# A change to a kernel

A Trainium2 kernel in Tile. Each change is traced through the code before it is run; then its result is given, and at the end why.

## The inputs

From the reference program:

~~~python
D_MODEL = 2048
BATCH = 1
SEQ = 256
DEPTH = 1
HEAD_DIM = 128
MOBA_HEADS = D_MODEL // (2 * HEAD_DIM)
MOBA_BLOCK = 256
MOBA_TOPK = 3
MOBA_Q_CHUNK = 64
DIFF_HEADS = D_MODEL // (4 * HEAD_DIM)
DIFF_V_DIM = 2 * HEAD_DIM
DIFF_Q_BLOCK = 128
ROT_DIM = HEAD_DIM // 4
ROPE_THETA = 500000.0
D_FF = 4 * D_MODEL
PLE_DIM = 256
NORM_EPS = 1e-6
MOBA_WIDTH = MOBA_HEADS * HEAD_DIM
DIFF_QK_WIDTH = DIFF_HEADS * 2 * HEAD_DIM
DIFF_V_WIDTH = DIFF_HEADS * DIFF_V_DIM
IN_WIDTH = 3 * MOBA_WIDTH + 2 * DIFF_QK_WIDTH + DIFF_V_WIDTH + 2 * D_MODEL
kernel_name = "hybrid_moba_diffattn_gated_block"
F32 = jnp.float32
_drawn_inputs = setup_inputs
def setup_inputs(seed: int = 0) -> dict:
    key = jax.random.key(seed)
    ks = jax.random.split(key, 24)
    n = lambda k_, shape, s: jax.random.normal(k_, shape, F32) * s
    gain = lambda k_, dim: 1.0 + 0.02 * jax.random.normal(k_, (DEPTH, dim), F32)
    return {
        "x": n(ks[0], (BATCH, SEQ, D_MODEL), 1.0),
        "p": n(ks[1], (DEPTH, BATCH, SEQ, PLE_DIM), 1.0),
        "w_in": n(ks[2], (DEPTH, D_MODEL, IN_WIDTH), D_MODEL ** -0.5),
        "w_br_moba": n(ks[3], (DEPTH, MOBA_WIDTH, D_MODEL), MOBA_WIDTH ** -0.5),
        "w_br_diff": n(ks[4], (DEPTH, DIFF_V_WIDTH, D_MODEL), DIFF_V_WIDTH ** -0.5),
        "w_out": n(ks[5], (DEPTH, D_MODEL, D_MODEL), D_MODEL ** -0.5),
        "lambda_q1": n(ks[6], (DEPTH, HEAD_DIM), 0.1),
        "lambda_k1": n(ks[7], (DEPTH, HEAD_DIM), 0.1),
        "lambda_q2": n(ks[8], (DEPTH, HEAD_DIM), 0.1),
        "lambda_k2": n(ks[9], (DEPTH, HEAD_DIM), 0.1),
        "diff_subln_g": gain(ks[10], DIFF_V_DIM),
        "g_mix_pre": gain(ks[11], D_MODEL),
        "g_mix_post": gain(ks[12], D_MODEL),
        "w_up": n(ks[13], (DEPTH, D_MODEL, D_FF), D_MODEL ** -0.5),
        "w_down": n(ks[14], (DEPTH, D_FF, D_MODEL), D_FF ** -0.5),
        "g_mlp_pre": gain(ks[15], D_MODEL),
        "g_mlp_post": gain(ks[16], D_MODEL),
        "w_ple_proj": n(ks[17], (DEPTH, PLE_DIM, D_MODEL), PLE_DIM ** -0.5),
        "w_ple_gate": n(ks[18], (DEPTH, D_MODEL, D_MODEL), D_MODEL ** -0.5),
        "g_ple_pre": gain(ks[19], D_MODEL),
        "g_ple_post": gain(ks[20], D_MODEL),
    }
def setup_inputs(seed=0):
    import zlib
    import numpy as np
    out = dict(_drawn_inputs(seed))
    spreads = {}
    factors = {'diff_subln_g': 4.232,
     'g_mix_post': 4.345,
     'g_mlp_pre': 13.602,
     'g_mlp_post': 19.779,
     'g_ple_pre': 34.001,
     'g_ple_post': 26.587}
    for name, (base, spread) in spreads.items():
        noise = np.random.default_rng([zlib.crc32(name.encode()), seed]).standard_normal(out[name].shape)
        drawn = base * np.exp(spread * noise) if base else spread * noise
        out[name] = __import__('jax').numpy.asarray(drawn.astype(out[name].dtype))
    for name, factor in factors.items():
        out[name] = (out[name] * factor).astype(out[name].dtype)
    return out
~~~

## The kernel

This version passes the check below.

~~~python
import math
from collections import deque
from contextlib import ExitStack
import numpy as np
import concourse.bass as bass
import concourse.tile as tile
from concourse import mybir
from concourse._compat import with_exitstack
F32 = mybir.dt.float32
F32R = mybir.dt.float32r
I32 = mybir.dt.int32
AF = mybir.ActivationFunctionType
ALU = mybir.AluOpType
AX = mybir.AxisListType
PSUM = bass.MemoryType.PSUM
P = 128
T = 256
D = 2048
NT = D // P
DFF = 8192
PLE = 256
HD = 128
ROT = 32
HALF = 16
THETA = 500000.0
EPS = 1e-6
CW = 512
KT = 2
LAMBDA_INIT = 0.8 - 0.6 * math.exp(-0.3 * 0)
SCALE = HD ** -0.5
NEG = -3.0e38
NB = 7
NRAW = 4
AHEAD = 5
WAIT = (4, 6)
POOLN = (2, 1, 2, 1, 2, 1, 2, 1)
C_ID = 0
C_MASK = 128
C_COS = 384
C_SIN = 448
C_END = 512
def shape_constants():
    c = np.zeros((P, C_END), np.float32)
    c[:, C_ID:C_ID + P] = np.eye(P, dtype=np.float32)
    i = np.arange(P)
    c[:, C_MASK + P:C_MASK + 2 * P] = np.where(i[None, :] <= i[:, None], np.float32(0), np.float32(NEG))
    inv = np.float32(1.0) / np.power(np.float32(THETA), np.arange(HALF, dtype=np.float32) * np.float32(2.0) / np.float32(ROT))
    ang = np.arange(T, dtype=np.float32)[:, None] * inv.astype(np.float32)[None, :]
    cos, sin = np.cos(ang).astype(np.float32), np.sin(ang).astype(np.float32)
    for m in range(2):
        r = slice(m * P, (m + 1) * P)
        c[:, C_COS + m * ROT:C_COS + (m + 1) * ROT] = np.concatenate([cos[r], cos[r]], 1)
        c[:, C_SIN + m * ROT:C_SIN + (m + 1) * ROT] = np.concatenate([-sin[r], sin[r]], 1)
    return c
class Chunk:
    def __init__(self, w, kts, col, src, lead=0, trail=0):
        self.w, self.kts, self.col, self.src = w, kts, col, src
        self.post = self.hook = self.ahead = None
        self.pool = {}
        self.fine = len(kts) == 2
        n = len(kts) // KT
        self.subs = [kts[i * KT:(i + 1) * KT] for i in range(n)]
        both = [(s, m) for s in range(lead, n - trail) for m in range(2)]
        self.order = [(s, 0) for s in range(lead)] + [(s, 1) for s in range(lead)] + both
        self.order += [(s, m) for m in range(2) for s in range(n - trail, n)]
@with_exitstack
def tile_hybrid_block(ctx: ExitStack, tc: tile.TileContext, a, out: bass.AP):
    nc = tc.nc
    pe, act, dve = nc.tensor, nc.scalar, nc.vector
    x_d = a["x"][0]
    p_d = a["p"][0, 0]
    w_in, w_bm, w_bd, w_out = a["w_in"][0], a["w_br_moba"][0], a["w_br_diff"][0], a["w_out"][0]
    w_up, w_down, w_pp, w_pg = a["w_up"][0], a["w_down"][0], a["w_ple_proj"][0], a["w_ple_gate"][0]
    cst = ctx.enter_context(tc.tile_pool(name="cst", bufs=1))
    wp = ctx.enter_context(tc.tile_pool(name="wp", bufs=1))
    tp = ctx.enter_context(tc.tile_pool(name="tp", bufs=1))
    sm = ctx.enter_context(tc.tile_pool(name="sm", bufs=4))
    ps = ctx.enter_context(tc.tile_pool(name="ps", bufs=1, space=PSUM))
    ctx.enter_context(tc.manual_schedule())
    def aux(name):
        return ps.tile([P, 512], F32, name=name, tag="aux", bufs=4)
    con = cst.tile([P, C_END], F32, name="con")
    ident = con[:, C_ID:C_ID + P]
    mask = con[:, C_MASK:C_MASK + 2 * P]
    gT = [cst.tile([P, NT], F32, name=f"gT{i}") for i in range(3)]
    gr = [cst.tile([NT, P], F32, name=f"gr{i}") for i in range(3)]
    lamv = cst.tile([P, 4, HD], F32, name="lamv")
    gsub = cst.tile([P, 2 * HD], F32, name="gsub")
    lam = cst.tile([P, 1], F32, name="lam")
    nc.sync.dma_start(con[:, 0:P], a["consts"][:, 0:P])
    nc.sync.dma_start(gr[0], a["g_mix_pre"][0].rearrange("(k p) -> k p", p=P))
    def load_small():
        for i, g in ((1, "g_mlp_pre"), (2, "g_ple_pre")):
            nc.sync.dma_start(gr[i], a[g][0].rearrange("(k p) -> k p", p=P))
        nc.sync.dma_start(con[:, P:C_END], a["consts"][:, P:C_END])
        for i, n in enumerate(("lambda_q1", "lambda_k1", "lambda_q2", "lambda_k2")):
            nc.sync.dma_start(lamv[:, i, :], a[n][0:1, :].to_broadcast([P, HD]))
        nc.sync.dma_start(gsub, a["diff_subln_g"][0:1, :].to_broadcast([P, 2 * HD]))
    def setup_gain(i):
        g_ps = aux("g_ps")
        pe.transpose(g_ps[:, 0:NT], gr[i], ident[0:NT, 0:NT])
        dve.tensor_copy(gT[i], g_ps[:, 0:NT])
    def setup_lambda():
        lp = sm.tile([P, 2, HD], F32, name="lp", bufs=1)
        lv = lamv.rearrange("p (a b) d -> p a b d", b=2)
        dve.tensor_mul(lp, lv[:, :, 0, :], lv[:, :, 1, :])
        ls = sm.tile([P, 2], F32, name="ls", bufs=1)
        dve.tensor_reduce(ls, lp, AX.X, ALU.add)
        le = sm.tile([P, 2], F32, name="le", bufs=1)
        act.activation(le, ls, AF.Exp)
        nl = sm.tile([P, 1], F32, name="nl", bufs=1)
        dve.tensor_sub(nl, le[:, 1:2], le[:, 0:1])
        dve.tensor_scalar(lam, nl, -LAMBDA_INIT, None, op0=ALU.add)
        dve.tensor_scalar(gsub, gsub, 1.0 - LAMBDA_INIT, None, op0=ALU.mult)
    def rstd(ss, n, out_ap, tag):
        w = ss.shape[-1]
        v = sm.tile([P, w], F32, name="v", tag=f"v{tag}", bufs=2)
        dve.tensor_scalar(v, ss, 1.0 / n, EPS, op0=ALU.mult, op1=ALU.add)
        yi = sm.tile([P, w], I32, name="yi", tag=f"yi{tag}", bufs=2)
        dve.tensor_scalar(yi, v.bitcast(I32), 1, None, op0=ALU.logical_shift_right)
        y = sm.tile([P, w], F32, name="y", tag=f"y{tag}", bufs=2)
        dve.tensor_scalar(y.bitcast(I32), yi, -1.0, 1597463007.0, op0=ALU.mult, op1=ALU.add)
        dve.tensor_scalar(v, v, -0.5, None, op0=ALU.mult)
        t = sm.tile([P, w], F32, name="t", tag=f"t{tag}", bufs=2)
        for i in range(3):
            if w == 1:
                dve.tensor_scalar(t, v, y, y, op0=ALU.mult, op1=ALU.mult)
            else:
                dve.tensor_mul(t, y, y)
                dve.tensor_mul(t, t, v)
            dve.scalar_tensor_tensor(out_ap if i == 2 else y, t, 1.5, y, op0=ALU.add, op1=ALU.mult)
    class Tbuf:
        def __init__(self, tag, name):
            self.t = [tp.tile([P, 4, 2, T], F32R, name=f"{name}{i}", tag=tag, bufs=4) for i in range(4)]
            self.hi = [t[:, :, 0, :] for t in self.t]
            self.lo = [t[:, :, 1, :] for t in self.t]
        def get(self, kt, m):
            g, j = divmod(kt, 4)
            s = slice(m * P, (m + 1) * P)
            return self.hi[g][:, j, s], self.lo[g][:, j, s]
        def both(self, kt):
            return self.t[kt // 4][:, kt % 4].rearrange("p a t -> p (a t)")
    def split(hi, lo, src):
        act.activation(hi, src, AF.Copy)
        dve.tensor_sub(lo, src, hi.bitcast(F32))
    def turn(src):
        t_ps = aux("t_ps")
        for j in range(4):
            pe.transpose(t_ps[:, j * P:(j + 1) * P], src[:, j * P:(j + 1) * P], ident)
        return t_ps.rearrange("p (j t) -> p j t", j=4)
    def turned(t_ps, dst, kg, m, gain=None):
        s = slice(m * P, (m + 1) * P)
        if gain is not None:
            ug = sm.tile([P, 4, P], F32, name="ug", tag="w2", bufs=4)
            dve.tensor_mul(ug, t_ps, gT[gain][:, 4 * kg:4 * kg + 4].unsqueeze(2).to_broadcast([P, 4, P]))
            t_ps = ug
        split(dst.hi[kg][:, :, s], dst.lo[kg][:, :, s], t_ps)
    chunks = []
    todo = []
    conv = {}
    state = {"conv": 0, "used": 0}
    tasks = deque()
    def convert(i):
        c, s = todo[i]
        kts = c.subs[s]
        n = len(kts)
        raw = wp.tile([P, KT, CW], F32, name="raw", tag="raw", bufs=NRAW)
        k0 = kts[0] * P
        nc.sync.dma_start(raw[:, :n, :], c.w[k0:k0 + n * P, c.col:c.col + CW].rearrange("(k p) c -> p k c", p=P))
        hi = wp.tile([P, KT, CW], F32R, name="whi", tag="whi", bufs=NB)
        lo = wp.tile([P, KT, CW], F32R, name="wlo", tag="wlo", bufs=NB)
        np_ = c.pool.get(s, 0)
        cuts = [slice(j, j + 1) for j in range(n)] if i < 2 else [slice(0, n)]
        for j in cuts:
            act.activation(hi[:, j], raw[:, j], AF.Copy)
        for j in cuts if np_ in (0, n) else [slice(0, np_), slice(np_, n)]:
            eng = nc.gpsimd if j.start < np_ else dve
            eng.tensor_sub(lo[:, j], raw[:, j], hi[:, j].bitcast(F32))
        conv[i] = (hi, lo)
    def ensure(i):
        last = min(i, state["used"] + NB - 1, len(todo) - 1)
        while state["conv"] <= last:
            convert(state["conv"])
            state["conv"] += 1
    def tick():
        for t in list(tasks):
            if next(t, "end") == "end":
                tasks.remove(t)
    def finish(t):
        if t in tasks:
            for _ in t:
                pass
            tasks.remove(t)
    def start(t):
        tasks.append(t)
        return t
    def plan(cs):
        for c in cs:
            c.base = len(todo)
            todo.extend((c, s) for s in range(len(c.subs)))
    def run(c):
        n = len(c.subs)
        acc = [ps.tile([P, CW], F32, name=f"acc{m}", tag="acc", bufs=4) for m in range(2)]
        left = {s: 2 for s in range(n)}
        done = [0, 0]
        for s, m in c.order:
            i = c.base + s
            ensure(i + (c.ahead(s) if c.ahead else AHEAD))
            if c.hook:
                c.hook(s, m)
            hi, lo = conv[i]
            for j, kt in enumerate(c.subs[s]):
                ah, al = c.src.get(kt, m)
                first = done[m] == 0
                done[m] += 1
                last = done[m] == len(c.kts)
                pe.matmul(acc[m], lhsT=ah, rhs=hi[:, j, :], start=first, stop=False)
                pe.matmul(acc[m], lhsT=ah, rhs=lo[:, j, :], start=False, stop=False)
                pe.matmul(acc[m], lhsT=al, rhs=hi[:, j, :], start=False, stop=last)
            left[s] -= 1
            if left[s] == 0:
                del conv[i]
                state["used"] = max(state["used"], i + 1)
            if done[m] == len(c.kts) and c.post:
                c.post(m, acc[m])
            if m == 1 or left[s] or c.fine:
                tick()
    def run_t(c):
        n = len(c.subs)
        acc = [ps.tile([P, 2, T], F32, name=f"acct{q}", tag="acc", bufs=4) for q in range(4)]
        groups = [[0, 1]] + [[i] for i in range(2, n - 2)] + [[n - 2, n - 1]]
        for ss in groups:
            ensure(c.base + ss[0] + AHEAD)
            for q in range(4):
                ws = slice(q * P, (q + 1) * P)
                for s in ss:
                    hi, lo = conv[c.base + s]
                    for j, kt in enumerate(c.subs[s]):
                        mv = c.src.both(kt)
                        first, last = kt == c.kts[0], kt == c.kts[-1]
                        pe.matmul(acc[q].rearrange("p a t -> p (a t)"), lhsT=hi[:, j, ws], rhs=mv, start=first, stop=False)
                        pe.matmul(acc[q][:, 0], lhsT=lo[:, j, ws], rhs=mv[:, 0:T], start=False, stop=last)
                    if q == 3:
                        del conv[c.base + s]
                        state["used"] = c.base + s + 1
                if ss[-1] == n - 1:
                    c.post(q, acc[q])
            for s in ss:
                tick()
    ph1 = ctx.enter_context(ExitStack())
    gp = ph1.enter_context(tc.tile_pool(name="gp", bufs=1))
    ph2 = ph1.enter_context(ExitStack())
    at = ph2.enter_context(tc.tile_pool(name="at", bufs=1))
    uT = Tbuf("A", "u")
    oT = Tbuf("B", "o")
    x_sb = [gp.tile([P, 2, 2, CW], F32, name=f"x{i}", tag="xg", bufs=2) for i in range(2)]
    rs1 = cst.tile([P, 2], F32, name="rs1")
    qT, kT, V = {}, {}, {}
    def post_qk(u, store, name):
        st = at.tile([P, 2, CW], F32, name="st", tag="st", bufs=2)
        def rope():
            r = st.rearrange("p m (h d) -> p m h d", d=HD)
            t1 = at.tile([P, 2, 4, ROT], F32, name="t1", tag="t1", bufs=1)
            t2 = at.tile([P, 2, 4, ROT], F32, name="t2", tag="t2", bufs=1)
            cs = con[:, C_COS:C_COS + 2 * ROT].rearrange("p (m d) -> p m d", m=2).unsqueeze(2)
            sn = con[:, C_SIN:C_SIN + 2 * ROT].rearrange("p (m d) -> p m d", m=2).unsqueeze(2)
            dve.tensor_mul(t1, r[:, :, :, 0:ROT], cs.to_broadcast([P, 2, 4, ROT]))
            dve.tensor_mul(t2[:, :, :, 0:HALF], r[:, :, :, HALF:ROT], sn[:, :, :, 0:HALF].to_broadcast([P, 2, 4, HALF]))
            dve.tensor_mul(t2[:, :, :, HALF:ROT], r[:, :, :, 0:HALF], sn[:, :, :, HALF:ROT].to_broadcast([P, 2, 4, HALF]))
            dve.tensor_add(r[:, :, :, 0:ROT], t1, t2)
            for _ in range(5 if (u, name) == (0, "qT") else 2):
                yield
            dst = at.tile([P, 4, T], F32, name=name, tag=name, bufs=1)
            store[u] = dst
            for m in range(2):
                t_ps = aux("qk_ps")
                for h in range(4):
                    pe.transpose(t_ps[:, h * P:(h + 1) * P], st[:, m, h * HD:(h + 1) * HD], ident)
                yield
                act.activation(dst[:, :, m * P:(m + 1) * P], t_ps.rearrange("p (h t) -> p h t", h=4), AF.Copy)
        def post(m, acc):
            act.activation(st[:, m, :], acc, AF.Copy, scale=rs1[:, m:m + 1])
            if m == 1:
                start(rope())
        return post
    def post_v(u):
        V[u] = at.tile([P, 2, CW], F32, name="V", tag="V", bufs=1)
        def post(m, acc):
            act.activation(V[u][:, m, :], acc, AF.Copy, scale=rs1[:, m:m + 1])
            if m == 1:
                start(attention(u))
        return post
    def attention(u):
        diff = u >= 2
        for _ in range(3):
            yield
        q, k, v = qT[u], kT[u], V[u]
        sums = sm.tile([P, 3, 4], F32, name="sums", tag="sums", bufs=2)
        S = []
        for g in range(3):
            heads = range(4) if g == 0 else range(2 * g - 2, 2 * g)
            n, w = (4, P) if g == 0 else (2, T)
            m = min(g, 1)
            s_ps = aux("s_ps").rearrange("p (h k) -> p h k", h=n)
            for j, h in enumerate(heads):
                pe.matmul(s_ps[:, j, :], lhsT=q[:, h, m * P:(m + 1) * P], rhs=k[:, h, 0:w], start=True, stop=True)
            yield
            sb = at.tile([P, n, w], F32, name=f"S{g}", tag=f"S{g}", bufs=1)
            S.append(sb)
            dve.tensor_add(sb, s_ps, mask[:, T - w:T].unsqueeze(1).to_broadcast([P, n, w]))
            mx = sm.tile([P, 4], F32, name="mx", tag="mx", bufs=2)
            dve.tensor_reduce(mx[:, :n], sb, AX.X, ALU.max)
            nb = sm.tile([P, 4], F32, name="nb", tag="nb", bufs=2)
            dve.tensor_scalar(nb[:, :n], mx[:, :n], -SCALE, None, op0=ALU.mult)
            yield
            for j in range(n):
                act.activation(sb[:, j, :], sb[:, j, :], AF.Exp, bias=nb[:, j:j + 1], scale=SCALE,
                               accum_out=sums[:, g, j:j + 1])
                if j == n // 2 - 1:
                    yield
        yield
        rec = sm.tile([P, 3, 4], F32, name="rec", tag="rec", bufs=2)
        for g in range(3):
            n, w = (4, P) if g == 0 else (2, T)
            dve.reciprocal(rec[:, g, :n], sums[:, g, :n])
            if diff:
                dve.tensor_scalar(rec[:, g, 1:n:2], rec[:, g, 1:n:2], lam, None, op0=ALU.mult)
            dve.tensor_mul(S[g], S[g], rec[:, g, :n].unsqueeze(2).to_broadcast([P, n, w]))
            if diff:
                pr = S[g].rearrange("p (h c) k -> p h c k", c=2)
                dve.tensor_add(pr[:, :, 0, :], pr[:, :, 0, :], pr[:, :, 1, :])
            yield
        yield
        PT = at.tile([P, 4, 3, P], F32, name="PT", tag="PT", bufs=1)
        if diff:
            b0, b1 = aux("p_ps"), aux("p_ps")
            for h in range(2):
                pe.transpose(b0[:, h * P:(h + 1) * P], S[0][:, 2 * h, :], ident)
            for h in range(2):
                for kb in range(2):
                    pe.transpose(b1[:, (2 * h + kb) * P:(2 * h + kb + 1) * P], S[h + 1][:, 0, kb * P:(kb + 1) * P], ident)
            yield
            act.activation(PT[:, 0:2, 0, :], b0[:, 0:2 * P].rearrange("p (h t) -> p h t", h=2), AF.Copy)
            dve.tensor_copy(PT[:, 0:2, 1:3, :], b1.rearrange("p (h b t) -> p h b t", h=2, b=2))
        else:
            b0 = aux("p_ps")
            for h in range(4):
                pe.transpose(b0[:, h * P:(h + 1) * P], S[0][:, h, :], ident)
            yield
            act.activation(PT[:, :, 0, :], b0.rearrange("p (h t) -> p h t", h=4), AF.Copy)
            for g in (1, 2):
                b1 = aux("p_ps")
                for h in range(2):
                    for kb in range(2):
                        pe.transpose(b1[:, (2 * h + kb) * P:(2 * h + kb + 1) * P], S[g][:, h, kb * P:(kb + 1) * P], ident)
                yield
                dve.tensor_copy(PT[:, 2 * g - 2:2 * g, 1:3, :], b1.rearrange("p (h b t) -> p h b t", h=2, b=2))
        yield
        yield
        if not diff:
            for g in range(2):
                o_ps = aux("o_ps").rearrange("p (h t) -> p h t", h=2)
                for j in range(2):
                    h = 2 * g + j
                    pe.matmul(o_ps[:, j, :], lhsT=v[:, 0, h * HD:(h + 1) * HD],
                              rhs=PT[:, h, 0:2, :].rearrange("p b t -> p (b t)"), start=True, stop=False)
                    pe.matmul(o_ps[:, j, P:T], lhsT=v[:, 1, h * HD:(h + 1) * HD], rhs=PT[:, h, 2, :], start=False, stop=True)
                yield
                split(oT.hi[u][:, 2 * g:2 * g + 2, :], oT.lo[u][:, 2 * g:2 * g + 2, :], o_ps)
            return
        ssd = sm.tile([P, 4], F32, name="ssd", tag="ssd", bufs=1)
        o_ps = []
        ob = at.tile([P, 2, 2, T], F32, name="ob", tag="st", bufs=2)
        for m in range(2):
            o = aux("o_ps").rearrange("p (h d) -> p h d", h=2)
            o_ps.append(o)
            for h in range(2):
                vs = slice(h * T, (h + 1) * T)
                pe.matmul(o[:, h, :], lhsT=PT[:, h, m, :], rhs=v[:, 0, vs], start=True, stop=(m == 0))
                if m:
                    pe.matmul(o[:, h, :], lhsT=PT[:, h, 2, :], rhs=v[:, 1, vs], start=False, stop=True)
            yield
            for h in range(2):
                act.activation(ob[:, m, h, :], o[:, h, :], AF.Square, accum_out=ssd[:, 2 * m + h:2 * m + h + 1])
        yield
        rd = sm.tile([P, 4], F32, name="rd", tag="rd", bufs=1)
        rstd(ssd, 2 * HD, rd, "d")
        yield
        for m in range(2):
            for h in range(2):
                dve.scalar_tensor_tensor(ob[:, m, h, :], o_ps[m][:, h, :], rd[:, 2 * m + h:2 * m + h + 1], gsub,
                                         op0=ALU.mult, op1=ALU.mult)
        yield
        yield
        for m in range(2):
            t_ps = turn(ob[:, m].rearrange("p h d -> p (h d)"))
            yield
            turned(t_ps, oT, u, m)
    G = {}
    def post_gate(n, which, pool, early):
        if n not in G:
            G[n] = pool.tile([P, 2, 2, CW], F32, name="G", tag="xg", bufs=2)
        def post(m, acc):
            act.activation(G[n][:, which, m, :], acc, AF.Copy if early else AF.Sigmoid, scale=rs1[:, m:m + 1])
        return post
    mT = None
    at2 = None
    def post_branch(n, which):
        def post(m, acc):
            g = G[n][:, which, m, :]
            dve.tensor_mul(g, acc, g)
            if which == 1:
                dve.tensor_add(g, G[n][:, 0, m, :], g)
                if m == 1:
                    start(mix(n))
        return post
    def mix(n):
        for _ in range(3):
            yield
        for m in range(2):
            t_ps = turn(G[n][:, 1, m, :])
            yield
            turned(t_ps, mT, n, m)
    all_kt = list(range(NT))
    c_in = []
    seq = []
    for u in range(4):
        base = 0 if u < 2 else 3072
        off = (u % 2) * CW
        for j, kind in enumerate("qkv"):
            seq.append(("in", u, kind, base + j * 1024 + off))
    for tag, u, kind, col in seq:
        if kind == "v":
            pre_post = lambda u=u: post_v(u)
        else:
            pre_post = lambda u=u, kind=kind: post_qk(u, qT if kind == "q" else kT, kind + "T")
        c = Chunk(w_in, all_kt, col, uT)
        c.make = pre_post
        c_in.append(c)
    g_ch = {}
    for n in range(4):
        for wh in range(2):
            c = Chunk(w_in, all_kt, 6144 + 2048 * wh + n * CW, uT)
            c.make = lambda n=n, wh=wh: post_gate(n, wh, gp if n < 2 else at2, n < 2)
            g_ch[n, wh] = c
    br = {}
    for n in range(4):
        for wh in range(2):
            c = Chunk(w_bm if wh == 0 else w_bd, list(range(8)), n * CW, None)
            c.make = lambda n=n, wh=wh: post_branch(n, wh)
            br[n, wh] = c
    class Off:
        def __init__(self, t, o):
            self.t, self.o = t, o
        def get(self, kt, m):
            return self.t.get(kt + self.o, m)
    for n in range(4):
        br[n, 0].src = Off(oT, 0)
        br[n, 1].src = Off(oT, 8)
    order1 = c_in + [g_ch[n, wh] for n in range(4) for wh in range(2)] + [br[n, wh] for n in range(4) for wh in range(2)]
    o_ch = [Chunk(w_out, all_kt, n * CW, None, trail=6 if n == 3 else 0) for n in range(4)]
    pp_ch = [Chunk(w_pp, [0, 1], n * CW, None) for n in range(4)]
    up_ch = [Chunk(w_up, all_kt, n * CW, None, lead=6 if n == 0 else 0) for n in range(16)]
    dn_ch = [[Chunk(w_down, [16 * g + k for k in range(NT)], n * CW, None,
                    trail=6 if (g, n) == (3, 3) else 0) for n in range(4)] for g in range(4)]
    pg_ch = [Chunk(w_pg, all_kt, n * CW, None, lead=6 if n == 0 else 0, trail=6 if n == 3 else 0) for n in range(4)]
    order2 = list(o_ch) + pp_ch[:2]
    for g in range(4):
        order2 += up_ch[4 * g:4 * g + 4] + dn_ch[g]
    order2 += pp_ch[2:] + pg_ch
    for c in (pp_ch[0], pp_ch[1], pp_ch[2], pp_ch[3]):
        c.pool = {0: 2}
    for c in (up_ch[0], pg_ch[0]):
        c.pool = {i: POOLN[i] for i in range(8)}
    plan(order1 + order2)
    ss1 = sm.tile([P, 2, 4], F32, name="ss1", bufs=1)
    def load_x(kg):
        nc.sync.dma_start(x_sb[kg // 2][:, kg % 2], x_d[:, kg * CW:(kg + 1) * CW].rearrange("(m p) c -> p m c", p=P))
    xt = {}
    def first(s, m):
        kg = (s + 1) // 2
        if s % 2 == 0:
            if m and kg < 3:
                xt.update({mm: turn(x_sb[(kg + 1) // 2][:, (kg + 1) % 2, mm]) for mm in range(2)})
            if m and kg < 2:
                load_x(kg + 2)
            junk = at.tile([P, CW], F32, name="junk", tag="t1", bufs=1)
            act.activation(junk, x_sb[kg // 2][:, kg % 2, m], AF.Square, accum_out=ss1[:, m, kg:kg + 1])
        elif kg < 4:
            turned(xt[m], uT, kg, m, 0)
        if (s, m) == (5, 1):
            load_small()
        if (s, m) == (7, 0):
            ss1t = sm.tile([P, 2], F32, name="ss1t", bufs=1)
            dve.tensor_reduce(ss1t, ss1, AX.X, ALU.add)
            rstd(ss1t, D, rs1, "x")
    z = sm.tile([P, P], F32, name="z", tag="w2", bufs=4)
    dve.memset(z, 0.0)
    def warm(n):
        w = aux("warm")
        for i in range(n):
            pe.matmul(w[:, 0:P], lhsT=z, rhs=z, start=True, stop=True)
    load_x(0)
    warm(5)
    setup_gain(0)
    t_ps = [turn(x_sb[0][:, 0, m]) for m in range(2)]
    warm(4)
    turned(t_ps[0], uT, 0, 0, 0)
    ensure(0)
    turned(t_ps[1], uT, 0, 1, 0)
    ensure(1)
    load_x(1)
    c_in[0].hook = first
    c_in[0].ahead = lambda s: 2 if s < 4 else s - 1
    c_in[0].pool = {i: 1 for i in range(2, 8)}
    for c in order1:
        if c is g_ch[2, 0]:
            while tasks:
                tick()
            ph2.close()
            at2 = ph1.enter_context(tc.tile_pool(name="at2", bufs=1))
            for n in range(2):
                for wh in range(2):
                    act.activation(G[n][:, wh], G[n][:, wh], AF.Sigmoid)
        if c is br[0, 0]:
            mT = Tbuf("A", "m")
        c.post = c.make()
        run(c)
        if c is c_in[0]:
            setup_lambda()
            setup_gain(1)
            setup_gain(2)
    def settle(s, m):
        nonlocal b2, h, og, pTh, pTl
        if (s, m) != (4, 0):
            return
        while tasks:
            tick()
        ph1.close()
        b2 = ctx.enter_context(tc.tile_pool(name="b2", bufs=1))
        h = [b2.tile([P, D], F32, name=f"h{m}") for m in range(2)]
        og = [b2.tile([P, D], F32, name=f"og{m}", tag=f"og{m}", bufs=1) for m in range(2)]
        p_sb = sm.tile([P, 2, PLE], F32, name="p_sb", tag="w2", bufs=4)
        nc.sync.dma_start(p_sb, p_d.rearrange("(m p) c -> p m c", p=P))
        pTh = b2.tile([P, 2, T], F32R, name="pTh")
        pTl = b2.tile([P, 2, T], F32R, name="pTl")
        start(turn_p(p_sb))
        o_ch[0].post = post_out(0)
    def turn_p(p_sb):
        for _ in range(7):
            yield
        for i in range(2):
            nc.sync.dma_start(h[i], x_d[i * P:(i + 1) * P, :])
        p_ps = aux("pl_ps")
        for m in range(2):
            for j in range(2):
                pe.transpose(p_ps[:, (j * 2 + m) * P:(j * 2 + m + 1) * P], p_sb[:, m, j * P:(j + 1) * P], ident)
        yield
        split(pTh, pTl, p_ps.rearrange("p (j t) -> p j t", j=2))
    b2 = h = og = pTh = pTl = None
    def bcast(name, n):
        t = b2.tile([P, CW], F32, name="gb", tag="gb", bufs=2)
        nc.sync.dma_start(t, a[name][0:1, n * CW:(n + 1) * CW].to_broadcast([P, CW]))
        return t
    def newstat(name):
        return [sm.tile([P, 4], F32, name=f"{name}{m}", tag=f"{name}{m}", bufs=1) for m in range(2)]
    def sq_acc(src, dst):
        j = sm.tile([P, CW], F32, name="sq", tag="w2", bufs=4)
        act.activation(j, src, AF.Square, accum_out=dst)
    def total_rstd(ss, m, name):
        t = sm.tile([P, 1], F32, name="tot", tag="tot", bufs=2)
        dve.tensor_reduce(t, ss[m], AX.X, ALU.add)
        r = sm.tile([P, 1], F32, name=name, tag=f"{name}{m}", bufs=1)
        rstd(t, D, r, "n")
        return r
    def residual(m, og, ss, dst, gain, name):
        r = total_rstd(ss, m, name)
        t_ps = {}
        def add(kg):
            s = slice(kg * CW, (kg + 1) * CW)
            dve.scalar_tensor_tensor(h[m][:, s], og[m][:, s], r, h[m][:, s], op0=ALU.mult, op1=ALU.add)
        add(0)
        add(1)
        for _ in range(WAIT[m]):
            yield
        for i in range(5):
            if i < 2:
                add(i + 2)
            if i:
                turned(t_ps.pop(i - 1), dst, i - 1, m, gain)
            if i < 4:
                t_ps[i] = turn(h[m][:, i * CW:(i + 1) * CW])
            yield
    def rms_h(keep, name):
        sh = sm.tile([P, 2, 4], F32, name="sh", tag="sh", bufs=1)
        for m in range(2):
            while resid[m] in tasks:
                yield
            for kg in range(4):
                j = sm.tile([P, CW], F32, name="sq", tag="w2", bufs=4)
                act.activation(j, h[m][:, kg * CW:(kg + 1) * CW], AF.Square, accum_out=sh[:, m, kg:kg + 1])
                if kg % 2:
                    yield
        t = sm.tile([P, 2], F32, name="tot2", tag="tot2", bufs=1)
        dve.tensor_reduce(t, sh, AX.X, ALU.add)
        r = sm.tile([P, 2], F32, name=name, tag=name, bufs=1)
        rstd(t, D, r, "n2")
        for m in range(2):
            keep[m] = r[:, m:m + 1]
    u2T = None
    rs2, rs3 = {}, {}
    resid = {}
    ss_o = newstat("sso")
    def post_out(n):
        gb = bcast("g_mix_post", n)
        def post(m, acc):
            s = slice(n * CW, (n + 1) * CW)
            sq_acc(acc, ss_o[m][:, n:n + 1])
            dve.tensor_mul(og[m][:, s], acc, gb)
            if n == 3:
                resid[m] = start(residual(m, og, ss_o, u2T, 1, "r2"))
                if m:
                    start(rms_h(rs2, "rs2"))
        return post
    u2T = Tbuf("B", "u2")
    o_ch[0].hook = settle
    for n, c in enumerate(o_ch):
        c.src = mT
        if n:
            c.post = post_out(n)
        run(c)
    class Pt:
        def get(self, kt, m):
            s = slice(m * P, (m + 1) * P)
            return pTh[:, kt, s], pTl[:, kt, s]
    E = {}
    def post_pp(n):
        pool, tag, bufs = (b2, "E", 2) if n < 2 else (tp, "A", 4)
        E[n] = pool.tile([P, 2, CW], F32, name="E", tag=tag, bufs=bufs)
        def post(m, acc):
            act.activation(E[n][:, m, :], acc, AF.Copy)
        return post
    def run_pp(n):
        c = pp_ch[n]
        c.src, c.post = Pt(), post_pp(n)
        run(c)
    run_pp(0)
    run_pp(1)
    hT = None
    def post_up(n):
        def post(m, acc):
            r = sm.tile([P, CW], F32, name="r", tag="w2", bufs=4)
            act.activation(r, acc, AF.Relu)
            dve.tensor_mul(r, r, r)
            start(up_turn(r, n, m))
        return post
    def up_turn(r, n, m):
        yield
        yield
        t_ps = turn(r)
        yield
        turned(t_ps, hT, n % 4, m)
    def post_up_t(n):
        def post(q, acc):
            if q % 2 == 0:
                post.r = sm.tile([P, 2, T], F32, name="r", tag="w2", bufs=4)
            r = post.r
            act.activation(r[:, q % 2], acc[:, 1], AF.Copy)
            dve.tensor_add(r[:, q % 2], acc[:, 0], r[:, q % 2])
            if q % 2:
                dve.scalar_tensor_tensor(r, r, 0.0, r, op0=ALU.max, op1=ALU.mult)
                split(hT.hi[n % 4][:, q - 1:q + 1], hT.lo[n % 4][:, q - 1:q + 1], r)
        return post
    sq2 = {}
    def square_rs2(m):
        sq2[m] = sm.tile([P, 1], F32, name="sq2", tag=f"sq2{m}", bufs=1)
        dve.tensor_mul(sq2[m], rs2[m], rs2[m])
    ss_f = newstat("ssf")
    def post_dn(g, n):
        gb = bcast("g_mlp_post", n) if g == 3 else None
        def post(m, acc):
            s = slice(n * CW, (n + 1) * CW)
            if g == 0:
                if n == 0:
                    square_rs2(m)
                act.activation(og[m][:, s], acc, AF.Copy, scale=sq2[m])
                return
            dve.scalar_tensor_tensor(og[m][:, s], acc, sq2[m], og[m][:, s], op0=ALU.mult, op1=ALU.add)
            if g == 3:
                sq_acc(og[m][:, s], ss_f[m][:, n:n + 1])
                dve.tensor_mul(og[m][:, s], og[m][:, s], gb)
                if n == 3:
                    resid[m] = start(residual(m, og, ss_f, u3T, 2, "r3"))
                    if m:
                        pg_ch[0].hook = settle_rms(start(rms_h(rs3, "rs3")))
        return post
    def settle_rms(t):
        def hook(s, m):
            if (s, m) == (7, 0):
                finish(t)
        return hook
    u3T = None
    for g in range(4):
        hT = Tbuf("A", f"h{g}")
        for n in range(4):
            c = up_ch[4 * g + n]
            c.src = u2T
            if g == 0 and n == 0:
                c.post = post_up(n)
                run(c)
            else:
                c.post = post_up_t(4 * g + n)
                run_t(c)
        if g == 3:
            u3T = Tbuf("B", "u3")
        for n in range(4):
            c = dn_ch[g][n]
            c.src = type("S", (), {"get": staticmethod(lambda kt, m, b=hT: b.get(kt % NT, m))})
            c.post = post_dn(g, n)
            run(c)
    run_pp(2)
    run_pp(3)
    ss_e = newstat("sse")
    def post_pg(n):
        gb = bcast("g_ple_post", n)
        def post(m, acc):
            s = slice(n * CW, (n + 1) * CW)
            e = E[n][:, m, :]
            act.activation(og[m][:, s], acc, AF.Sigmoid, scale=rs3[m])
            dve.tensor_mul(e, e, og[m][:, s])
            sq_acc(e, ss_e[m][:, n:n + 1])
            dve.tensor_mul(og[m][:, s], e, gb)
            if n == 3:
                r = total_rstd(ss_e, m, "re")
                for kg in range(4):
                    s = slice(kg * CW, (kg + 1) * CW)
                    dve.scalar_tensor_tensor(og[m][:, s], og[m][:, s], r, h[m][:, s], op0=ALU.mult, op1=ALU.add)
                    nc.sync.dma_start(out[0, m * P:(m + 1) * P, s], og[m][:, s])
        return post
    for n, c in enumerate(pg_ch):
        c.src, c.post = u3T, post_pg(n)
        run(c)
    while tasks:
        tick()
_INS = ["x", "p", "w_in", "w_br_moba", "w_br_diff", "w_out", "lambda_q1", "lambda_k1", "lambda_q2", "lambda_k2",
        "diff_subln_g", "g_mix_pre", "g_mix_post", "w_up", "w_down", "g_mlp_pre", "g_mlp_post", "w_ple_proj",
        "w_ple_gate", "g_ple_pre", "g_ple_post"]
def kernel(**inputs):
    import concourse.bacc as _bacc
    from concourse.bass_utils import run_bass_kernel_spmd as _run
    nc = _bacc.Bacc("TRN2", target_bir_lowering=False, num_devices=1)
    arrays, aps = {}, {}
    given = {name: np.ascontiguousarray(inputs[name]) for name in _INS}
    given["consts"] = shape_constants()
    for name, v in given.items():
        arrays[f"in_{name}"] = v
        aps[name] = nc.dram_tensor(f"in_{name}", v.shape, mybir.dt.from_np(v.dtype), kind="ExternalInput").ap()
    out = nc.dram_tensor("out", (1, T, D), F32, kind="ExternalOutput").ap()
    with tile.TileContext(nc) as tc:
        tile_hybrid_block(tc, aps, out)
    r = _run(nc, [arrays], core_ids=[0])
    return r.results[0]["out"]
~~~

## The check

Each version is built for the chip and then run in the instruction-level simulator with its race detector on. The run must end, and the outputs must be finite and agree with the reference within bounds. A version can fail by a data race, a semaphore race, a deadlock, NaN or inf, wrong values, a read of memory that it has not written, or a refusal by the build. The simulator fills memory that was never written with NaN and refuses most reads of bytes that still belong to an earlier tile. Tile gives a tile its slot at its first write; tiles of one tag take their slots in the order in which the code first writes them, while other ready work may be reordered; a deadlock over slots is found when the kernel is built.

## Change 1, to the kernel above

~~~diff
--- before.py
+++ after.py
@@ -484,13 +484,16 @@
                 xt.update({mm: turn(x_sb[(kg + 1) // 2][:, (kg + 1) % 2, mm]) for mm in range(2)})
             if m and kg < 2:
                 load_x(kg + 2)
-            junk = at.tile([P, CW], F32, name="junk", tag="t1", bufs=1)
-            act.activation(junk, x_sb[kg // 2][:, kg % 2, m], AF.Square, accum_out=ss1[:, m, kg:kg + 1])
         elif kg < 4:
             turned(xt[m], uT, kg, m, 0)
+        if s > 2:
+            k = {3: 0, 5: 1, 6: 2, 7: 3}.get(s)
+            if k is not None:
+                junk = at.tile([P, CW], F32, name="junk", tag="t1", bufs=1)
+                act.activation(junk, x_sb[k // 2][:, k % 2, m], AF.Square, accum_out=ss1[:, m, k:k + 1])
         if (s, m) == (5, 1):
             load_small()
-        if (s, m) == (7, 0):
+        if (s, m) == (7, 1):
             ss1t = sm.tile([P, 2], F32, name="ss1t", bufs=1)
             dve.tensor_reduce(ss1t, ss1, AX.X, ALU.add)
             rstd(ss1t, D, rs1, "x")
@@ -581,11 +584,11 @@
             dve.scalar_tensor_tensor(h[m][:, s], og[m][:, s], r, h[m][:, s], op0=ALU.mult, op1=ALU.add)
         add(0)
         add(1)
-        for _ in range(WAIT[m]):
-            yield
-        for i in range(5):
+        for i in range(WAIT[m]):
+            yield
             if i < 2:
                 add(i + 2)
+        for i in range(5):
             if i:
                 turned(t_ps.pop(i - 1), dst, i - 1, m, gain)
             if i < 4:
@@ -593,9 +596,9 @@
             yield
     def rms_h(keep, name):
         sh = sm.tile([P, 2, 4], F32, name="sh", tag="sh", bufs=1)
+        while resid[0] in tasks or resid[1] in tasks:
+            yield
         for m in range(2):
-            while resid[m] in tasks:
-                yield
             for kg in range(4):
                 j = sm.tile([P, CW], F32, name="sq", tag="w2", bufs=4)
                 act.activation(j, h[m][:, kg * CW:(kg + 1) * CW], AF.Square, accum_out=sh[:, m, kg:kg + 1])
~~~

### Trace

1. The hunks in diff order.
 - Hunk 1a, `first`: the Square pass that fills `ss1[:, m, kg]` leaves the even `s` and goes to `s` = 3, 5, 6, 7 with `k` = 0, 1, 2, 3. It touches `junk` (pool `at`, tag `t1`, one slot), `x_sb` and `ss1`.
 - Hunk 1b, `first`: the block that reduces `ss1` into `ss1t` and calls `rstd(ss1t, D, rs1, "x")` moves from (7, 0) to (7, 1). It touches `ss1t` and `rs1`.
 - Hunk 2, `residual`: `add(2)` and `add(3)` move from the turning loop into the waiting loop. They touch `og[m]` and `h[m]`.
 - Hunk 3, `rms_h`: one wait for both residual tasks replaces the wait per `m`. It touches `resid`, `tasks`, `sh` and tag `w2`.

2. Hunk 1a, sources. `x_sb[k // 2][:, k % 2, m]` gives k = 0, 1 in `x_sb[0]` and k = 2, 3 in `x_sb[1]`. `load_x(0)` and `load_x(1)` come before the first chunk. Inside the hook, `if m and kg < 2: load_x(kg + 2)` runs at (0, 1) with kg = 0, loading 2, and at (2, 1) with kg = (2+1)//2 = 1, loading 3. So k = 0 is read at s = 3, k = 1 at s = 5, k = 2 at s = 6 and k = 3 at s = 7, each issued after its load. Does a later read meet a reused `xg` slot? The next tiles of tag `xg` are the `G` tiles, made in `post_gate` from `g_ch[0, 0]` on, after all twelve `c_in` chunks. That closes it.

3. Hunk 1a, `junk`. Its slot in tag `t1` is next wanted by the rope's `t1`, started after `post(1, ...)`. All eight junk writes are issued before that. The tile is [128, 512] F32 as before, so the tag's size does not change. The operands are the same SBUF tensors on ScalarE, which is legal.

4. Hunk 1a, coverage of `ss1`. The s = 3, 5, 6, 7 visits with m = 0 and 1 write all eight columns `ss1[:, m, k]`. The last is `ss1[:, 1, 3]` at (7, 1), issued inside the same hook call just before the reduce. At (7, 0) that column would still be missing, which explains why the reduce moved. The reduce itself reads only written bytes.

5. Hunk 1b, who reads `rs1`? Its readers are the posts of the `c_in` chunks and the gate chunks. The first is the post of `c_in[0]`, which is `post_qk(0, qT, "qT")`: `act.activation(st[:, m, :], acc, AF.Copy, scale=rs1[:, m:m + 1])`.
 When does `run` call it for m = 0? `c_in[0]` is built by `Chunk(w_in, all_kt, col, uT)` with lead = trail = 0, so `order` is (0,0), (0,1), (1,0), ..., (6,1), (7,0), (7,1).
 Each visit adds two k tiles: `done[0]` is 2 after (0,0), 8 after (3,0), 14 after (6,0) and 16 after (7,0). `len(c.kts)` is 16.

6. The visit (7, 0) by hand. `c.hook(7, 0)`: kg = 4, so the `elif kg < 4` branch is skipped; k = 3, and `ss1[:, 0, 3]` is written. The test `(s, m) == (7, 1)` is false, so nothing writes `rs1`. Six matmuls follow and `done[0]` becomes 16. Then `if done[m] == len(c.kts) and c.post: c.post(m, acc[m])` calls `post(0, acc[0])`, an ACTIVATE that reads `rs1[:, 0:1]`.
 The visit (7, 1) comes next, and only its hook issues `rstd(ss1t, D, rs1, "x")`, whose third iteration writes `rs1`.

7. Does anything else write `rs1` earlier? It is `cst.tile([P, 2], F32, name="rs1")`, with no memset; the only write in the printed code is the `out_ap` of that `rstd` call. Could the scheduler place the read after the write? The dependency comes from program order: a read traced before the write gets a write-after-read edge, not a read-after-write one. `tc.manual_schedule()` is in force as well, and no printed line puts the later write first. So the scale operand of the first q chunk's rows 0..127 names bytes that nothing has written, on every schedule. ScalarE takes the scale as a [128, 1] pointer operand, per the Trainium skill's ScalarE page, so those bytes really are read. In the earlier code the `rstd` stood in the hook of (7, 0), before this post.

8. Hunk 2. `WAIT` is (4, 6), so i = 0 and i = 1 both occur and `add(2)`, `add(3)` run after the first and second yields. The turning loop reads `h[m]` columns 2 and 3 at i = 2 and 3, later still. The yield total stays 4 + 5 or 6 + 5. `og[m]` has all four columns from the n = 3 post before the task starts. This hunk closes.

9. Hunk 3. `rms_h` starts in the m = 1 post, when `resid[0]` and `resid[1]` both exist. Can `finish(t)` at (7, 0) of `pg_ch[0]` spin for ever, because it advances only `t`? `resid[1]` needs 6 + 5 yields plus its end, 12 steps. The ticks before (7, 0) are one at the end of the last down chunk, two each in `run_pp(2)` and `run_pp(3)`, and 14 in `pg_ch[0]` (its twelve lead visits and the two of s = 6). That is 19, more than 12, so both residuals are gone and the loop ends. For `rs2`, `square_rs2` comes after four up chunks, with far more ticks. This hunk closes.

10. Weighing. Hunks 2 and 3 and the moved Square passes hold. The moved `rstd` does not: the first post of the kernel that needs `rs1` is issued one visit before its only writer. It does not depend on timing and is met in the first chunk, before any output. The likely form is a read of never-written memory, reported as such by the builder or simulator. A NaN from the fill, or a refusal at build time, would be other faces of the same fault, less likely as the first report. The forecast is a read of unwritten `rs1`.

Verdict before the run: it reads memory that it has not written, or goes out of bounds (chance of passing: 2 in 100).

### Result

The version read memory that it had not written, or went out of bounds.

~~~text
RuntimeError: Attempt to read data for sbuf tensor rs1_100 (id: 26) accessed memory that's uninitialized
~~~

## Trying a fix

Steps 6 and 7 found it: `rs1_100` is `rs1`, read as the scale in `post(0, acc[0])` before its `rstd`. The repair must supply all of `ss1` before the hook of (7, 0) and reduce there; shifting the deferred passes to `s` = 3 to 6 keeps the deferral.

~~~diff
--- before.py
+++ after.py
@@ -488,5 +488,5 @@
             turned(xt[m], uT, kg, m, 0)
         if s > 2:
-            k = {3: 0, 5: 1, 6: 2, 7: 3}.get(s)
+            k = {3: 0, 4: 1, 5: 2, 6: 3}.get(s)
             if k is not None:
                 junk = at.tile([P, CW], F32, name="junk", tag="t1", bufs=1)
@@ -494,5 +494,5 @@
         if (s, m) == (5, 1):
             load_small()
-        if (s, m) == (7, 1):
+        if (s, m) == (7, 0):
             ss1t = sm.tile([P, 2], F32, name="ss1t", bufs=1)
             dve.tensor_reduce(ss1t, ss1, AX.X, ALU.add)
~~~

All eight columns of `ss1` are now written by (6, 1), and `rstd` writes `rs1` in the hook of (7, 0), before its first reader. The four loads are issued by (2, 1), so each pass follows its load; `junk` still precedes the rope's `t1`. No tile or slot is added. The remaining risk is a fault in the residual or `rms_h` hunks hidden by the early stop, though the tick count of step 9 leaves room. A pass is expected. Chance of passing: 92 in 100.

The patched version passed the check.

The pass confirms that `rs1` is now written before its first reader, so the patch cures the fault; the patched version was not run on a chip. It takes back the later visit of the reduce and moves the passes of k = 1, 2, 3 one `s` earlier than the change had them. The pass of k = 3 is thereby back at `s` = 6, where it stood before the change, so the try keeps the deferral only for k = 0, 1 and 2. Nor did `ss1` have to be complete before the hook of (7, 0): that hook could also issue the last passes for both `m` itself, so long as the reduce and the `rstd` come after them and before `post(0, acc[0])`. Hunks 2 and 3 passed only together with the repair, so neither is proven alone. No other place needs mending.

## Why change 1 failed

The rule comes from the code and from the check's uninitialized-read test: an ACTIVATE's read of its scale operand must follow a write of its bytes in program order. Before the change, the squares ended at (6, 1) and the reduce stood in the hook of (7, 0), which `run` calls ahead of that visit's post.

The message does not name the reading instruction; the post of m = 0 in `c_in[0]` is the only reader of `rs1` that the code issues before the `rstd`. A chip would be harmed too (not run): the first q chunk's rows 0 to 127 would be scaled by leftover SBUF bytes, since the Trainium skill's ScalarE page has the engine apply that pointer operand.

The trace in hindsight. The forecast was right, and step 6 decided it, with step 7 finding the single writer. The result settles that the fault shows as an uninitialized read rather than a NaN or a build refusal, which step 10 left open. One small slip: step 1 says the Square pass "leaves the even `s`", but 6 is even and still carries one, for k = 2. The recounts hold: 16 k tiles, eight `ss1` columns, 12 steps against 19 ticks in step 9. Steps 8 and 9 closed hunks that the patched version keeps unchanged, and its pass agrees with them. Step 4's remark on why the reduce moved is a guess about intent.

To carry over. When a change moves the first write of a tile, find the first read of those bytes in program order and check that the write still comes before it, and that everything the write is computed from has been written by then. Here the first read was the m = 0 post, which `run` issues one visit before the hook of (7, 1).
